# A change to a kernel

A Trainium2 kernel in raw Bass. Each change is traced through the code before it is run; then its result is given, and at the end why.

## The inputs

From the reference program:

~~~python
D_MODEL = 1024
BATCH = 1
SEQ = 512
DEPTH = 2
HEAD_DIM = 64
N_HEADS = D_MODEL // HEAD_DIM
N_MIXERS = 4
GROUP_HEADS = N_HEADS // N_MIXERS
GROUP_WIDTH = GROUP_HEADS * HEAD_DIM
D_FF = 4 * D_MODEL
NORM_EPS = 1e-6
Q_BLOCK = 128
NEG_INF = -1e30
FORCE = 1e30
TINY = 1e-30
N_BUCKETS = 32
MAX_DISTANCE = 128
N_BIAS_HEADS = 3 * GROUP_HEADS
MOBA_BLOCK = 256
MOBA_TOPK = 3
MOBA_Q_CHUNK = 64
NSA_KV_DIM = HEAD_DIM
CMP_LEN = 32
CMP_STRIDE = 16
CMP_HIDDEN = 256
SLC_LEN = 64
SLC_TOPN = 4
WINDOW = 512
DIFF_HALF = HEAD_DIM // 2
SPLIT_SIZES = ((GROUP_WIDTH,) * 3
               + (GROUP_WIDTH,) * 3
               + (GROUP_WIDTH,)
               + (NSA_KV_DIM,) * 6
               + (3 * GROUP_HEADS,)
               + (GROUP_WIDTH,) * 3)
D_IN = sum(SPLIT_SIZES)
D_FF_2 = 2816
D_POOL = 256
POOL_WINDOWS = (2, 4, 8, 16)
POOL_GROUP = D_POOL // len(POOL_WINDOWS)
D_CONV = 256
CONV_WIDTH = 3
NA_HEADS = 8
NA_HEAD_DIM = 64
D_NA = NA_HEADS * NA_HEAD_DIM
def setup_inputs(seed=0):
    out = dict(first_inputs(seed))
    for name, value in second_inputs(seed + 1).items():
        if name != "x":
            out[name + "_2"] = value
    return out
def setup_inputs(seed=0):
    import zlib
    import numpy as np
    out = dict(_drawn_inputs(seed))
    spreads = {}
    factors = {'cmp_pos_k': 23.094,
     'cmp_pos_v': 3.044,
     'diff_lambda': 15.2,
     'pool_scale_2': 3.249,
     'rpb_2': 64.0}
    for name, (base, spread) in spreads.items():
        noise = np.random.default_rng([zlib.crc32(name.encode()), seed]).standard_normal(out[name].shape)
        drawn = base * np.exp(spread * noise) if base else spread * noise
        out[name] = jnp.asarray(drawn.astype(out[name].dtype))
    for name, factor in factors.items():
        out[name] = (out[name] * factor).astype(out[name].dtype)
    return out
~~~

## The kernel

This version passes the check below. Parts that the changes do not touch are left out, as marked.

~~~python
import math
from collections import namedtuple
from contextlib import ExitStack
import numpy as np
import concourse.bass as bass
from concourse import mybir
ALU = mybir.AluOpType
ACT = mybir.ActivationFunctionType
AX = mybir.AxisListType
F32 = mybir.dt.float32
F32R = mybir.dt.float32r
P = 128
DEPTH = 2
SEQ = 512
D_MODEL = 1024
NT = SEQ // P
NC = D_MODEL // P
# ... lines 18 to 33 left out
DIFF_HALF = HEAD // 2
ALPHA = (2.0 * DEPTH) ** 0.25
POOL_WINDOWS = (2, 4, 8, 16)
GRID_W = 64
GRID_H = SEQ // GRID_W
NA_HEADS, NA_PAIRS = 8, 4
# ... lines 40 to 50 left out
PART = 8
PARTS1 = D_FF // P // PART
PARTS2 = (8, 8, 6)
assert sum(PARTS2) * P == D_FF2
SLOTS = 4
BLOCKS_AT = 12 * SEQ
PIECE = NC * P
R_ATT, R_OUT = 8, NC // SLOTS
R_UP, R_DOWN = PART // SLOTS, NC // SLOTS
ROUND_OUT = R_ATT
ROUND_MLP = ROUND_OUT + R_OUT
R_PART1 = R_UP + R_DOWN
ROUNDS1 = ROUND_MLP + PARTS1 * R_PART1
R_GU = [2 * n // SLOTS for n in PARTS2]
ROUNDS_FFN = sum(R_GU) + len(PARTS2) * R_DOWN
ROUND_NA = ROUNDS_FFN
NA_PIECES = 3 * NA_PAIRS + 8
ROUND_OUT2 = ROUND_NA + NA_PIECES // SLOTS
ROUND_FFN2 = ROUND_OUT2 + R_OUT
ROUNDS2 = ROUND_FFN2 + ROUNDS_FFN
ROUND_B2 = DEPTH * ROUNDS1
GP_SETUP = NC // 2
GP_MLP = 12 + NC
GP_PART1 = (PART + NC) // 2
GPS1 = GP_MLP + PARTS1 * GP_PART1
GP_FFN = sum(PARTS2) + len(PARTS2) * NC // 2
GP_NA = GP_FFN
GP_OUT2 = GP_NA + NA_PIECES // 2
GP_FFN2 = GP_OUT2 + NC // 2
GPS2 = GP_FFN2 + GP_FFN
GP_B2 = GP_SETUP + DEPTH * GPS1
SPLITS1, SPLITS2 = 1, 4
SPLIT_B2 = DEPTH * SPLITS1 + 1
ST_ATT, ST_MLP = range(2)
# ... lines 85 to 92 stand in the diff
NA_ORDER = ["v0", "q0", "k0"]
# ... lines 94 to 98 left out
STATS = 8
A_ORDER = ("c s w g p0 p1 C0 C1 v0 C2 C3 q0 C4 C5 k0 C6 C7 v1 "
           "q1 k1 v2 q2 k2 v3 q3 k3 v4 q4 k4 v5 q5 k5").split()
A_AT = {name: n for n, name in enumerate(A_ORDER)}
# ... lines 103 to 127 left out
    at, out = 0, {}
# ... lines 129 to 132 left out
CONST, CONST_W = columns(ident=P, ones=P, neg_rows=12, head_ones=P, strict=SEQ, cover=N_SLC, past=NT * N_SLC,
# ... lines 134 to 137 left out
def emit(nc, x_in, weights, const_in, bucket_in, par1_in, par2_in, table_in, rpb_in, out):
    with ExitStack() as ctx:
        def sb(name, shape, dtype=F32):
            return ctx.enter_context(nc.sbuf_tensor(name, shape, dtype))
        def sem(name):
            return ctx.enter_context(nc.semaphore(name))
        bias_rows = nc.dram_tensor("bias_rows", (12, SEQ + P), F32, kind="Internal").ap()
        bias_scratch = nc.dram_tensor("bias_scratch", (12, P, SEQ + P), F32, kind="Internal").ap()
        xT = sb("xT", [P, NC, SEQ])
        with ExitStack() as mixed_ctx:
            scaledH = mixed_ctx.enter_context(nc.sbuf_tensor("scaledH", [P, NC, SEQ], F32R))
        mixT = sb("mixT", [P, NC, SEQ])
        opH = sb("opH", [P, NC, SEQ], F32R)
        opL = sb("opL", [P, NC, SEQ], F32R)
        wraw = sb("wraw", [P, SLOTS, PIECE])
        wH = sb("wH", [P, SLOTS, PIECE], F32R)
        wL = sb("wL", [P, SLOTS, PIECE], F32R)
# ... lines 155 to 158 left out
            hidH = hidden_ctx.enter_context(nc.sbuf_tensor("hidH", [P, PART, SEQ], F32R))
            hidL = hidden_ctx.enter_context(nc.sbuf_tensor("hidL", [P, PART, SEQ], F32R))
# ... lines 161 to 164 left out
        with ExitStack() as scaled_ctx:
            scaled_ctx.enter_context(nc.sbuf_tensor("below_scaled", [P, 16 * SEQ], F32))
            scaledL = scaled_ctx.enter_context(nc.sbuf_tensor("scaledL", [P, NC, SEQ], F32R))
        big = sb("big", [P, 32 * SEQ])
        rows = sb("rows", [P, 2, SEQ])
# ... lines 170 to 174 left out
        def p2(name):
            return par2[:, PAR2[name][0]:PAR2[name][1]]
        ident, ones = c("ident"), c("ones")
        space = big[:, :].rearrange("p (f s) -> p f s", s=SEQ)
# ... lines 179 to 228 left out
        squares = space[:, 16:16 + NC, :]
        evac = space[:, 24:26, :]
# ... lines 231 to 236 stand in the diff
            assert place2[0] <= 1024
# ... lines 238 to 247 left out
        eps_norm, eps_ln, one_col = bit(1), bit(1), bit(1)
# ... lines 249 to 253 left out
        cmp_bias = sb("cmp_bias", [P, NT, HEADS, CMP_PAD])
        cmp_mask = sb("cmp_mask", [P, NT, HEADS, CMP_PAD])
# ... lines 256 to 261 stand in the diff
        acc = [bank("acc0"), bank("acc1")]
        scp = [bank("score0"), bank("score1")]
# ... lines 264 to 266 left out
        pieces_done = sem("pieces_done")
        evacuated = [sem("evacuated0"), sem("evacuated1")]
        const_rest = sem("const_rest")
# ... lines 270 to 276 stand in the diff
        pe_end, act_end, dve_end, pool_end = sem("pe_end"), sem("act_end"), sem("dve_end"), sem("pool_end")
        x_turned, vec_ready, vec_copied, tab_set, zeroed = (sem("x_turned"), sem("vec_ready"), sem("vec_copied"),
                                                            sem("tab_set"), sem("zeroed"))
        scaled_hi, scaled_lo, out_done = sem("scaled_hi"), sem("scaled_lo"), sem("out_done")
# ... lines 281 to 288 stand in the diff
        bias_loaded = [None if a is None else sem(f"bias_loaded{n}") for n, a in enumerate(stage_bias)]
# ... lines 290 to 311 left out
        def settle(eng, *waits):
            waits = [(s, eng.compute_val(value)) for s, value in waits]
            eng.wait_ge(const_loaded, 16)
            for s, value in waits:
                eng.wait_ge(s, value)
        def begin(eng, stage):
            settle(eng, *[(end, stage) for end in (pe_end, act_end, dve_end, pool_end)])
        def finish(eng, end):
            eng.drain().then_inc(end, 1)
# ... lines 321 to 356 left out
        def _(pe):
# ... lines 358 to 367 left out
            def group(j, rnd, gp, n=NC, hi=opH, lo=opL, ready=None):
                pe.wait_ge(evacuated[j % 2], gp + j // 2)
                product(j, rnd, acc[j % 2], n, hi, lo, ready)
            def four(rnd, gp, n=NC, hi=opH, lo=opL, ready=None):
                for j in range(SLOTS):
                    group(j, rnd, gp, n, hi, lo, ready if j == 0 else None)
            def down(rounds, gps, hids, n):
# ... lines 375 to 393 stand in the diff
                    pass
# ... lines 395 to 400 left out
            def three(accum, slot, w, k, first, last, hi=opH, lo=opL):
                pe.matmul(accum, wH[:, slot, w], hi[:, k, :], start=first, stop=False)
                pe.matmul(accum, wH[:, slot, w], lo[:, k, :], start=False, stop=False)
                return pe.matmul(accum, wL[:, slot, w], hi[:, k, :], start=False, stop=last)
            def attention(layer):
                at = layer * MAPS1
                done, gp = layer * (ROUNDS1 * SLOTS), layer * GPS1 + GP_SETUP
                def open_piece(name):
                    m = A_BANK[name]
# ... lines 410 to 426 stand in the diff
                        mm = three(to, slot, slice(k * P, (k + 1) * P), k, k == 0, k == NC - 1)
                        if k == NC - 1:
                            mm.then_inc(pieces_done, 1)
# ... lines 430 to 446 left out
                def compress(n):
                    slot = A_AT[f"C{n}"] % SLOTS
                    pe.wait_ge(split_done, done + (A_AT[f"C{n}"] + 1))
                    for k in range(per):
# ... lines 451 to 453 left out
                        to = scp[0][:, 0:CMP_HIDDEN]
                        pe.matmul(to, flatH[:, b], wH[:, slot, w], start=l == 0, stop=False)
# ... lines 456 to 462 stand in the diff
                    for t in range(NT):
# ... lines 464 to 620 left out
                rest_of(fill)
                rest_of(outs)
# ... lines 623 to 635 stand in the diff
                    mm = pe.matmul(accum, wL[:, slot, w], opH[:, k, :], start=False, stop=k == NC - 1)
                    if k == NC - 1:
                        mm.then_inc(pieces_done, 1)
                    if k in (2, 5, NC - 1):
                        yield
            def na_turn_values(layer, pair):
                pe.wait_ge(v_ready, layer * NA_PAIRS + (DEPTH * 6 + pair + 1))
# ... lines 643 to 649 stand in the diff
                gp = layer * GPS2 + (GP_B2 + GP_NA)
# ... lines 651 to 687 left out
# ... lines 688 to 695 stand in the diff
# ... lines 696 to 706 left out
                for i in range(2):
                    settle(pe, (pooled, layer * 2 + i + 1))
                    for g in range(2):
                        mm = pe.matmul(half_of(scp[i], g)[:, :], half_of(p2("pool_w"), g)[:, i * HEAD:(i + 1) * HEAD],
# ... lines 711 to 723 stand in the diff
                if k >= 2:
                    pe.wait_ge(evacuated[k % 2], k // 2)
# ... lines 726 to 740 left out
            with pe.Fori(0, DEPTH) as layer:
# ... lines 742 to 752 left out
                with pe.Fori(1, PARTS1) as part:
                    rounds = layer * ROUNDS1 + part * R_PART1 + ROUND_MLP
                    gps = layer * GPS1 + part * GP_PART1 + (GP_SETUP + GP_MLP)
# ... lines 756 to 776 stand in the diff
# ... lines 777 to 784 left out
        def _(act):
            def copy(to, src, scale=1.0):
                return act.activation(to, src, ACT.Copy, scale=scale)
            def power(rs, src, scale, eps, n_ready):
                act.activation(rs, src, ACT.Ln, scale=scale, bias=eps)
                act.drain()
                act.activation(rs, rs, ACT.Exp, scale=-0.5).then_inc(n_ready, 1)
            def op_high(src, k, n=None):
                if n is not None:
                    act.wait_ge(op_raw, n * NC + k + 1)
                copy(opH[:, k, :], src[:, k, :]).then_inc(op_hi, 1)
            def norm(n):
                act.wait_ge(summed, n + 1)
                power(rows[:, 0, :], scp[0][:, :], 1.0 / D_MODEL, eps_norm, rstd_ready)
# ... lines 799 to 816 stand in the diff
# ... lines 817 to 1003 left out
            def neighbourhood(layer):
# ... lines 1005 to 1055 left out
                for i in range(2):
# ... lines 1057 to 1063 stand in the diff
                    with act.Fori(0, r_gu) as r:
                        for j in range(2):
                            settle(act, (pieces_done, r * SLOTS + rounds * SLOTS + 2 * j + 1),
                                   *[(evacuated[1], r * 2 + count)][j:])
                            act.activation(evac[:, j, :], acc[0][:, :], ACT.Silu).then_inc(evacuated[0], 1)
# ... lines 1069 to 1075 stand in the diff
            act.preload_act_table_set("natural_log_exp_and_others")
            act.dma_start(bucket, bucket_in).then_inc(table_loaded, 16)
# ... lines 1078 to 1083 stand in the diff
                act.wait_ge(x_turned, k + 1)
                copy(xT[:, k, :], acc[0][:, :]).then_inc(evacuated[0], 1)
# ... lines 1086 to 1101 left out
            with act.Fori(0, DEPTH) as layer:
# ... lines 1103 to 1110 left out
                with act.Fori(0, PARTS1) as part:
                    gps = layer * GPS1 + part * GP_PART1 + (GP_SETUP + GP_MLP)
# ... lines 1113 to 1118 stand in the diff
            norm_high(DEPTH, xT)
            finish(act, act_end)
            with act.Fori(0, DEPTH) as layer:
                stage = layer * STAGES2 + ST_B2
# ... lines 1123 to 1132 stand in the diff
                              ).then_inc(rpb_loaded, 16)
                neighbourhood(layer)
# ... lines 1135 to 1148 stand in the diff
                copy(big[:, n * SEQ:(n + 1) * SEQ], acc[n % 2][:, :]).then_inc(out_copied, 1)
# ... lines 1150 to 1156 left out
        def _(dve):
            def split(rnd, slot):
                dve.wait_ge(w_loaded[slot], rnd * 16 + 32)
                dve.wait_ge(pieces_done, rnd * SLOTS + slot + 1)
                split_piece(slot)
            def split_piece(slot):
                dve.tensor_copy(wH[:, slot, :], wraw[:, slot, :])
# ... lines 1164 to 1199 stand in the diff
                g = gates[:, :, branch * HEADS:(branch + 1) * HEADS]
                return g.unsqueeze(3).to_broadcast([P, NT, HEADS, N_CMP])
            def attention(layer):
                at = layer * MAPS1
                gp = layer * GPS1 + GP_SETUP
# ... lines 1205 to 1551 left out
            def add_tile(rounds, r, j, scale):
                dve.wait_ge(pieces_done, r * SLOTS + rounds * SLOTS + j + 1)
                tile = r * SLOTS + j
                x = xT[:, tile, :] if isinstance(tile, int) else xT[:, bass.ds(tile, 1), :].rearrange("p a s -> p (a s)")
                if scale is None:
                    ins = dve.tensor_tensor(x, acc[j % 2][:, :], x, ALU.add)
                else:
                    ins = dve.scalar_tensor_tensor(x, x, scale, acc[j % 2][:, :], ALU.mult, ALU.add)
                ins.then_inc(evacuated[j % 2], 1)
            def add_out(rounds, scale=None):
                with dve.Fori(0, R_OUT) as r:
                    for j in range(SLOTS):
                        add_tile(rounds, r, j, scale)
                        split(r + rounds, j)
            def hidden_tile(a, tile):
                return a[:, bass.ds(tile, 1), :].rearrange("p a s -> p (a s)")
# ... lines 1568 to 1574 stand in the diff
                        for j in range(2):
                            split(r + rounds, 2 * j)
                            dve.wait_ge(silu_ready, silu + r * 2 + j + 1)
                            dve.wait_ge(pieces_done, r * SLOTS + rounds * SLOTS + 2 * j + 2)
                            dve.scalar_tensor_tensor(raw[:, j, :], acc[1][:, :], 0.5, evac[:, j, :], ALU.mult,
                                                     ALU.mult).then_inc(evacuated[1], 1)
                            dve.drain()
                            tile = r * 2 + j
                            dve.tensor_copy(hidden_tile(hidH, tile), raw[:, j, :])
# ... lines 1584 to 1590 stand in the diff
            dve.memset(eps_ln, LN_EPS)
# ... lines 1592 to 1606 left out
            with dve.Fori(0, DEPTH) as layer:
# ... lines 1608 to 1613 left out
                with dve.Fori(0, PARTS1) as part:
                    rounds = layer * ROUNDS1 + part * R_PART1 + ROUND_MLP
                    tiles = layer * (PARTS1 * PART) + part * PART
                    for j in range(PART):
# ... lines 1618 to 1621 left out
                        dve.scalar_tensor_tensor(evac[:, j % 2, :], acc[j % 2][:, :], 0.0, rows[:, 0, :],
                                                 ALU.max, ALU.mult).then_inc(evacuated[j % 2], 1)
                        dve.drain()
                        dve.tensor_tensor(raw[:, j % 2, :], evac[:, j % 2, :], evac[:, j % 2, :], ALU.mult)
                        split(rounds + j // SLOTS, j % SLOTS)
# ... lines 1627 to 1632 stand in the diff
            norm(2 * DEPTH, p1("final_norm"), xT, DEPTH * SPLITS1)
# ... lines 1634 to 1687 stand in the diff
# ... lines 1688 to 1712 left out
            finish(pool, pool_end)
# ... lines 1714 to 1720 stand in the diff
# ... lines 1721 to 1736 left out
                gps = layer * GPS1 + GP_SETUP
                for k in range(1, NC):
                    settle(pool, (chunk_squared, layer * NC + (k + 1)))
                    pool.tensor_tensor(stat, stat, chunk_squares[:, k % 2, :], ALU.add).then_inc(square_added, 1)
# ... lines 1741 to 1753 stand in the diff
                gp = layer * GPS2 + (GP_B2 + GP_NA)
                for pair in range(NA_PAIRS):
# ... lines 1756 to 1765 left out
                    if pair >= 2:
                        n = NA_AT[f"s{pair - 2}"]
# ... lines 1768 to 1777 stand in the diff
# ... lines 1778 to 1783 left out
        lo, hi = CONST[name]
# ... lines 1785 to 1822 left out
    at = np.concatenate([[0], np.cumsum(sizes)]).tolist()
# ... lines 1824 to 1850 left out
        for part in range(PARTS1):
# ... lines 1852 to 1856 left out
        def ffn(name):
            f0 = 0
            for n in PARTS2:
                for f in range(f0, f0 + n):
                    for part in ("gate", "up"):
                        put(g[f"{name}_w_{part}_2"][l][:, f * P:(f + 1) * P])
                for d in range(NC):
                    put(g[f"{name}_w_down_2"][l][f0 * P:(f0 + n) * P, d * P:(d + 1) * P])
                f0 += n
# ... lines 1866 to 1881 left out
        lo, hi = cols[name]
# ... lines 1883 to 1902 left out
        at = (RPB_PAD - 1 + (np.arange(NA_HEADS) * RPB_H * RPB_W)[None, :, None, None]
              + ((GRID_H - 1 - row)[:, None, None, None] + np.arange(GRID_H)[None, None, :, None]) * RPB_W
              - col[:, None, None, None] + np.arange(NA_REACH)[None, None, None, :])
# ... lines 1906 to 1934 left out
~~~

## The check

Each version is built for the chip and then run in the instruction-level simulator with its race detector on. The run must end, and the outputs must be finite and agree with the reference within bounds. A version can fail by a data race, a semaphore race, a deadlock, NaN or inf, wrong values, a read of memory that it has not written, or a refusal by the build. The simulator fills memory that was never written with NaN and refuses most reads of bytes that still belong to an earlier tile.

## Change 1, to the kernel above

~~~diff
--- before.py
+++ after.py
@@ -85,8 +85,8 @@
 STAGES1 = 2
 ST_FINAL = 1 + DEPTH * STAGES1
 ST_B2 = ST_FINAL + 1
-ST_FFN1, ST_LN0, ST_NA, ST_OUT2, ST_LN1, ST_FFN2, ST_LN2 = range(7)
-STAGES2 = 7
+ST_FFN1, ST_NA, ST_OUT2, ST_FFN2 = range(4)
+STAGES2 = 4
 ST_END = ST_B2 + DEPTH * STAGES2
 NA_UNITS = NA_PAIRS * NT
 NA_STEPS = NA_UNITS + 2
@@ -231,6 +231,8 @@
         raw = space[:, 26:28, :]
         chunk_squares = space[:, 28:30, :]
         stat = rows[:, 1, :]
+        square_sum, variance = space[:, 30, :], space[:, 31, :]
+        last_square = space[:, 30, :]
         place2 = [0]
         def bit(n):
             place2[0] += n
@@ -256,6 +258,8 @@
         pc = sb("pc", [P, NT, HEADS, CMP_PAD])
         pcg = sb("pcg", [P, NT, HEADS, CMP_PAD])
         beats = score[:, 0, :].rearrange("p (b n) -> p b n", b=2)
+        centre_row = sb("centre_row", [1, SEQ], F32R)
+        ones_row = sb("ones_row", [1, P], F32R)
         tab33 = sb("tab33", [N_BUCKETS + 1, 12])
         def bank(name):
             return ctx.enter_context(nc.psum_tensor(name, [P, SEQ], F32))
@@ -270,7 +274,12 @@
         const_loaded, x_loaded, table_loaded = sem("const_loaded"), sem("x_loaded"), sem("table_loaded")
         par_loaded, rpb_loaded = sem("par_loaded"), sem("rpb_loaded")
         split_done, high_done = sem("split_done"), sem("high_done")
-        op_raw, op_hi, op_lo, op_lo_pool = sem("op_raw"), sem("op_hi"), sem("op_lo"), sem("op_lo_pool")
+        op_raw, op_hi, op_lo = sem("op_raw"), sem("op_hi"), sem("op_lo")
+        last_squared, stat_full = sem("last_squared"), sem("stat_full")
+        centre_summed, centre_ready, centre_out, first_centred = (
+            sem("centre_summed"), sem("centre_ready"), sem("centre_out"), sem("first_centred"))
+        squares_added, ln_total, mean_squared, var_ready = (
+            sem("squares_added"), sem("ln_total"), sem("mean_squared"), sem("var_ready"))
         hid_ready, relu_ready = sem("hid_ready"), sem("relu_ready")
         bias_stored = sem("bias_stored")
         rows_stored, t5_loaded, stored = sem("rows_stored"), sem("t5_loaded"), sem("stored")
@@ -281,8 +290,8 @@
         squared, summed, rstd_ready = sem("squared"), sem("summed"), sem("rstd_ready")
         chunk_squared, square_added = sem("chunk_squared"), sem("square_added")
         stat_ready, ln_stat_ready = sem("stat_ready"), sem("ln_stat_ready")
-        ln_summed, centred, ln_squared, ln_var, ln_rstd, ln_scaled = (
-            sem("ln_summed"), sem("centred"), sem("ln_squared"), sem("ln_var"), sem("ln_rstd"), sem("ln_scaled"))
+        ln_summed, ln_squared, ln_var, ln_rstd, ln_scaled = (
+            sem("ln_summed"), sem("ln_squared"), sem("ln_var"), sem("ln_rstd"), sem("ln_scaled"))
         lam_dots, lam_exps = sem("lam_dots"), sem("lam_exps")
         v_ready = sem("v_ready")
         v_turned, v_copied = sem("v_turned"), sem("v_copied")
@@ -375,19 +384,48 @@
                 for r in range(R_DOWN):
                     four(r + rounds, r * 2 + gps, n, hidH, hidL,
                          (lambda k: (hid_ready, hids + k + 1)) if r == 0 else None)
-            def op_ready(n):
-                return lambda k: ((op_lo, op_lo_pool)[k % 2], n * (NC // 2) + (k // 2 + 1))
+            def first_pair(n, rnd, gp):
+                for j in range(2):
+                    pe.wait_ge(evacuated[j], gp)
+                    pe.wait_ge(split_done, rnd * SLOTS + (j + 1))
+                for k in range(NC):
+                    pe.wait_ge(op_hi, n * NC + (k + 1))
+                    w = slice(k * P, (k + 1) * P)
+                    for j in range(2):
+                        pe.matmul(acc[j][:, :], wH[:, j, w], opH[:, k, :], start=k == 0, stop=False)
+                        pe.matmul(acc[j][:, :], wL[:, j, w], opH[:, k, :], start=False, stop=False)
+                for j in range(2):
+                    for k in range(NC):
+                        pe.wait_ge(op_lo, n * NC + (k + 1))
+                        mm = pe.matmul(acc[j][:, :], wH[:, j, k * P:(k + 1) * P], opL[:, k, :],
+                                       start=False, stop=k == NC - 1)
+                    mm.then_inc(pieces_done, 1)
+            def centred_group(d, rounds, gp, n, hi, lo, m):
+                rnd, slot, accum = rounds + d // SLOTS, d % SLOTS, acc[d % 2][:, :]
+                pe.wait_ge(evacuated[d % 2], gp + d // 2)
+                pe.wait_ge(split_done, rnd * SLOTS + (slot + 1))
+                for k in range(n):
+                    w = slice(k * P, (k + 1) * P)
+                    pe.matmul(accum, wH[:, slot, w], hi[:, k, :], start=k == 0, stop=False)
+                    pe.matmul(accum, wH[:, slot, w], lo[:, k, :], start=False, stop=False)
+                    pe.matmul(accum, wL[:, slot, w], hi[:, k, :], start=False, stop=False)
+                    if d == 2 and k == n - 4:
+                        pe.wait_ge(evacuated[0], gp + 1)
+                        pe.matmul(scp[0][:, :], ones, xT[:, 0, :], start=True, stop=True).then_inc(centre_summed, 1)
+                if d == 2:
+                    pe.wait_ge(centre_ready, m + 1)
+                    pe.matmul(scp[1][:, :], ones_row[:, :], centre_row[:, :], start=True, stop=True
+                              ).then_inc(centre_out, 1)
+                pe.matmul(accum, ones_row[:, :], centre_row[:, :], start=False, stop=True).then_inc(pieces_done, 1)
             def norm(n):
-                settle(pe, (stat_ready, n))
+                settle(pe, (stat_full, n))
                 pe.matmul(scp[0][:, :], ones, stat, start=True, stop=True).then_inc(summed, 1)
                 finish(pe, pe_end)
-            def layer_norm(n):
-                settle(pe, (ln_stat_ready, n + 1))
+            def layer_norm(m):
+                settle(pe, (ln_total, m * 2 + 1))
                 pe.matmul(scp[0][:, :], ones, stat, start=True, stop=True).then_inc(ln_summed, 1)
-                for k in range(NC):
-                    pe.wait_ge(ln_squared, n * NC + k + 1)
-                    mm = pe.matmul(scp[1][:, :], ones, squares[:, k, :], start=k == 0, stop=k == NC - 1)
-                mm.then_inc(ln_var, 1)
+                settle(pe, (ln_total, m * 2 + 2))
+                pe.matmul(scp[1][:, :], ones, square_sum, start=True, stop=True).then_inc(ln_var, 1)
                 finish(pe, pe_end)
             def rest_of(fill):
                 for _ in fill:
@@ -410,17 +448,6 @@
                     pe.wait_ge(evacuated[m % 2], gp + m // 2)
                     pe.wait_ge(split_done, done + (A_AT[name] + 1))
                     return A_AT[name] % SLOTS, acc[m % 2][:, :]
-                def first_two(ready):
-                    c_slot, c_to = open_piece("c")
-                    s_slot, s_to = open_piece("s")
-                    for k in range(NC):
-                        pe.wait_ge(*ready(k))
-                        w = slice(k * P, (k + 1) * P)
-                        c_last = three(c_to, c_slot, w, k, k == 0, k == NC - 1)
-                        s_last = three(s_to, s_slot, w, k, k == 0, k == NC - 1)
-                        if k == NC - 1:
-                            c_last.then_inc(pieces_done, 1)
-                            s_last.then_inc(pieces_done, 1)
                 def piece(name):
                     slot, to = open_piece(name)
                     for k in range(NC):
@@ -456,7 +483,7 @@
                         pe.matmul(to, flatH[:, b], wL[:, slot, w], start=False, stop=False)
                         mm = pe.matmul(to, flatL[:, b], wH[:, slot, w], start=False, stop=l == CMP_LEN - 1)
                     mm.then_inc(pieces_done, 1)
-                first_two(op_ready(layer * SPLITS1))
+                first_pair(layer * SPLITS1, layer * ROUNDS1, gp)
                 rest_of(pieces(("w", "g", "p0", "p1")))
                 for i, name, to in ((1, "s", trp[0]), (2, "w", trp[1]), (3, "g", outp)):
                     landed(name)
@@ -623,13 +650,11 @@
                 for d in range(NC):
                     rest_of(out_group(d, MIX_ORDER[OUT_A:], d * OUT_B, OUT_A, 24 + NC + d))
                 finish(pe, pe_end)
-            def na_piece(layer, n, ready=None):
+            def na_piece(layer, n):
                 pe.wait_ge(evacuated[n % 2], layer * GPS2 + (GP_B2 + GP_NA + n // 2))
                 pe.wait_ge(split_done, layer * (ROUNDS2 * SLOTS) + ((ROUND_B2 + ROUND_NA) * SLOTS + n + 1))
                 slot, accum = n % SLOTS, acc[n % 2][:, :]
                 for k in range(NC):
-                    if ready is not None:
-                        pe.wait_ge(*ready(k))
                     w = slice(k * P, (k + 1) * P)
                     pe.matmul(accum, wH[:, slot, w], opH[:, k, :], start=k == 0, stop=False)
                     pe.matmul(accum, wH[:, slot, w], opL[:, k, :], start=False, stop=False)
@@ -643,7 +668,7 @@
                 for t in range(NT):
                     mm = pe.transpose(spare[:, t * P:(t + 1) * P], vT[:, t * P:(t + 1) * P], ident)
                 mm.then_inc(v_turned, 1)
-            def neighbourhood(layer, ready):
+            def neighbourhood(layer):
                 mb = layer * (2 * NA_UNITS) + DEPTH * MAPS1
                 nb = layer * (2 * NA_UNITS) + DEPTH * NORMS1
                 tb = layer * (2 * NA_UNITS) + DEPTH * TRS1
@@ -688,8 +713,8 @@
                 def fills():
                     for n in range(3, NA_PIECES):
                         yield from na_piece(layer, n)
-                for n in range(3):
-                    rest_of(na_piece(layer, n, ready if n == 0 else None))
+                first_pair(layer * SPLITS2 + SPLIT_B2, layer * ROUNDS2 + (ROUND_B2 + ROUND_NA), gp)
+                rest_of(na_piece(layer, 2))
                 na_turn_values(layer, 0)
                 fill = fills()
                 for i in range(NA_STEPS):
@@ -711,13 +736,24 @@
                                        half_of(side[:, i, :], g), start=True, stop=True)
                     mm.then_inc(pool_mm, 1)
                 finish(pe, pe_end)
-            def ffn(split, rounds, gps, hids):
+            def ffn(split, rounds, gps, hids, m):
                 for part, (r_gu, n) in enumerate(zip(R_GU, PARTS2)):
-                    with pe.Fori(0, r_gu) as r:
-                        four(r + rounds, r * 2 + gps, ready=op_ready(split) if part == 0 else None)
-                    down(rounds + r_gu, gps + n, hids, n)
+                    if part == 0:
+                        first_pair(split, rounds, gps)
+                        for j in range(2, SLOTS):
+                            group(j, rounds, gps)
+                    with pe.Fori(1 if part == 0 else 0, r_gu) as r:
+                        four(r + rounds, r * 2 + gps)
+                    if part == len(PARTS2) - 1:
+                        for d in range(NC):
+                            if d < 2:
+                                group(d, rounds + r_gu, gps + n, n, hidH, hidL,
+                                      (lambda k: (hid_ready, hids + k + 1)) if d == 0 else None)
+                            else:
+                                centred_group(d, rounds + r_gu, gps + n, n, hidH, hidL, m)
+                    else:
+                        down(rounds + r_gu, gps + n, hids, n)
                     rounds, gps, hids = rounds + r_gu + R_DOWN, gps + n + NC // 2, hids + n
-                finish(pe, pe_end)
             pe.wait_ge(const_loaded, 16)
             pe.wait_ge(x_loaded, 16)
             for k in range(NC):
@@ -756,21 +792,20 @@
                     with pe.Fori(0, R_UP) as r:
                         four(r + rounds, r * 2 + gps, NC, scaledH, scaledL)
                     down(rounds + R_UP, gps + PART // 2, layer * (PARTS1 * PART) + part * PART, PART)
-                finish(pe, pe_end)
-                norm(layer * 2 + 2)
+                norm(layer + 1)
             with pe.Fori(0, DEPTH) as layer:
                 stage = layer * STAGES2 + ST_B2
                 rounds, gps = layer * ROUNDS2 + ROUND_B2, layer * GPS2 + GP_B2
                 hids = layer * (2 * sum(PARTS2)) + DEPTH * PARTS1 * PART
-                ffn(layer * SPLITS2 + (SPLIT_B2 - 1), rounds, gps, hids)
+                ffn(layer * SPLITS2 + (SPLIT_B2 - 1), rounds, gps, hids, layer * 3)
                 layer_norm(layer * 3)
-                neighbourhood(layer, op_ready(layer * SPLITS2 + SPLIT_B2))
-                with pe.Fori(0, R_OUT) as r:
-                    four(rounds + r + ROUND_OUT2, gps + r * 2 + GP_OUT2,
-                         ready=op_ready(layer * SPLITS2 + (SPLIT_B2 + 1)))
-                finish(pe, pe_end)
+                neighbourhood(layer)
+                first_pair(layer * SPLITS2 + (SPLIT_B2 + 1), rounds + ROUND_OUT2, gps + GP_OUT2)
+                for d in range(2, NC):
+                    centred_group(d, rounds + ROUND_OUT2, gps + GP_OUT2, NC, opH, opL, layer * 3 + 1)
                 layer_norm(layer * 3 + 1)
-                ffn(layer * SPLITS2 + (SPLIT_B2 + 2), rounds + ROUND_FFN2, gps + GP_FFN2, hids + sum(PARTS2))
+                ffn(layer * SPLITS2 + (SPLIT_B2 + 2), rounds + ROUND_FFN2, gps + GP_FFN2, hids + sum(PARTS2),
+                    layer * 3 + 2)
                 layer_norm(layer * 3 + 2)
             begin(pe, ST_END)
             for n in range(2 * NT):
@@ -799,18 +834,27 @@
             def norm_high(at, to):
                 for k in range(NC):
                     op_high(to, k, at)
-            def layer_norm(n):
+            def centred_squares(m, gp):
+                act.wait_ge(centre_summed, m + 1)
+                copy(centre_row[:, :], scp[0][0:1, :], -1.0 / P).then_inc(centre_ready, 1)
                 for k in range(NC):
-                    act.wait_ge(centred, n * NC + k + 1)
-                    act.activation(squares[:, k, :], xT[:, k, :], ACT.Square).then_inc(ln_squared, 1)
-                act.wait_ge(ln_var, n + 1)
-                power(rows[:, 0, :], scp[1][:, :], 1.0 / D_MODEL, eps_ln, ln_rstd)
-            def shift(n, which):
+                    if k < 2:
+                        act.wait_ge(first_centred, m + 1)
+                    else:
+                        settle(act, (evacuated[k % 2], gp + (k // 2 + 1)), (squares_added, m * (NC - 1) + (k - 1)))
+                    act.activation(chunk_squares[:, k % 2, :], xT[:, k, :], ACT.Square).then_inc(ln_squared, 1)
+            def layer_norm(m, at, which):
+                act.wait_ge(ln_summed, m + 1)
+                act.activation(variance, scp[0][:, :], ACT.Square, scale=1.0 / D_MODEL).then_inc(mean_squared, 1)
+                act.wait_ge(var_ready, m + 1)
+                power(rows[:, 0, :], variance, 1.0, eps_ln, ln_rstd)
+                biases = [p2("ln_b")[:, which * NC + k:which * NC + k + 1] for k in range(NC)]
                 for k in range(NC):
-                    act.wait_ge(ln_scaled, n * NC + k + 1)
-                    bias = p2("ln_b")[:, which * NC + k:which * NC + k + 1]
-                    act.activation(opH[:, k, :], xT[:, k, :], ACT.Identity, bias=bias)
-                    act.activation(xT[:, k, :], xT[:, k, :], ACT.Identity, bias=bias).then_inc(op_hi, 1)
+                    act.wait_ge(ln_scaled, m * NC + k + 1)
+                    act.activation(opH[:, k, :], xT[:, k, :], ACT.Identity, bias=biases[k]).then_inc(op_hi, 1)
+                for k in range(NC):
+                    act.wait_ge(op_lo, at * NC + k + 1)
+                    act.activation(xT[:, k, :], xT[:, k, :], ACT.Identity, bias=biases[k])
                 finish(act, act_end)
             def load_t5(to, head, heads, loaded):
                 act.dma_start(to, bass.AP(bias_scratch.tensor, head * (P * (SEQ + P)) + (P - 1),
@@ -1057,7 +1101,7 @@
                     act.wait_ge(pool_mm, layer * 2 + i + 1)
                     act.activation(mixT[:, i, :], scp[i][:, :], ACT.Copy, scale=p2("pool_scale")[:, i:i + 1])
                 finish(act, act_end)
-            def ffn(stage, rounds, count):
+            def ffn(stage, rounds, count, m, at, which):
                 begin(act, stage)
                 act.preload_act_table(ACT.Silu)
                 for r_gu, n in zip(R_GU, PARTS2):
@@ -1069,7 +1113,8 @@
                             act.drain().then_inc(silu_ready, 1)
                     rounds, count = rounds + r_gu + R_DOWN, count + n + NC // 2
                 act.preload_act_table_set("natural_log_exp_and_others")
-                finish(act, act_end)
+                centred_squares(m, count - NC // 2)
+                layer_norm(m, at, which)
             def load_par1(layer):
                 act.dma_start(par1[:, :], par1_in[bass.ds(layer, 1)].rearrange("o p n -> p (o n)")
                               ).then_inc(par_loaded, 16)
@@ -1078,6 +1123,7 @@
             act.dma_start(tab33[0:N_BUCKETS, :], table_in).then_inc(table_loaded, 16)
             load_par1(0)
             act.wait_ge(const_loaded, 16)
+            copy(ones_row[:, :], ones[0:1, :])
             act.wait_ge(zeroed, 1)
             copy(tab33[N_BUCKETS:N_BUCKETS + 1, :], c("neg_rows")[N_BUCKETS:N_BUCKETS + 1, :]).then_inc(tab_set, 1)
             for k in range(0, NC, 2):
@@ -1113,6 +1159,8 @@
                     for j in range(PART):
                         settle(act, (evacuated[j % 2], gps + (j // 2 + 1)))
                         act.activation(hidH[:, j, :], evac[:, j % 2, :], ACT.Square).then_inc(relu_ready, 1)
+                settle(act, (evacuated[1], layer * GPS1 + (GPS1 + GP_SETUP)))
+                act.activation(last_square, xT[:, NC - 1, :], ACT.Square).then_inc(last_squared, 1)
                 finish(act, act_end)
             begin(act, ST_FINAL)
             norm(2 * DEPTH)
@@ -1123,10 +1171,8 @@
                 begin(act, stage + ST_FFN1)
                 act.dma_start(par2[:, :], par2_in[bass.ds(layer, 1), :, 0:PAR2_W].rearrange("o p n -> p (o n)")
                               ).then_inc(par_loaded, 16)
-                ffn(stage + ST_FFN1, layer * ROUNDS2 + ROUND_B2, layer * GPS2 + GP_B2)
-                begin(act, stage + ST_LN0)
-                layer_norm(layer * 3)
-                shift(layer * 3, 0)
+                ffn(stage + ST_FFN1, layer * ROUNDS2 + ROUND_B2, layer * GPS2 + GP_B2,
+                    layer * 3, layer * SPLITS2 + SPLIT_B2, 0)
                 begin(act, stage + ST_NA)
                 act.dma_start(rpb_raw.rearrange("p h r k -> p (h r k)"),
                               par2_in[bass.ds(layer, 1), :, PAR2_W:PAR2_W + raw_size].rearrange("o p n -> p (o n)")
@@ -1135,14 +1181,10 @@
                 begin(act, stage + ST_OUT2)
                 for k in range(NC):
                     op_high(mixT, k)
-                finish(act, act_end)
-                begin(act, stage + ST_LN1)
-                layer_norm(layer * 3 + 1)
-                shift(layer * 3 + 1, 1)
-                ffn(stage + ST_FFN2, layer * ROUNDS2 + (ROUND_B2 + ROUND_FFN2), layer * GPS2 + (GP_B2 + GP_FFN2))
-                begin(act, stage + ST_LN2)
-                layer_norm(layer * 3 + 2)
-                shift(layer * 3 + 2, 2)
+                centred_squares(layer * 3 + 1, layer * GPS2 + (GP_B2 + GP_OUT2))
+                layer_norm(layer * 3 + 1, layer * SPLITS2 + (SPLIT_B2 + 2), 1)
+                ffn(stage + ST_FFN2, layer * ROUNDS2 + (ROUND_B2 + ROUND_FFN2), layer * GPS2 + (GP_B2 + GP_FFN2),
+                    layer * 3 + 2, layer * SPLITS2 + (SPLIT_B2 + 3), 2)
             begin(act, ST_END)
             for n in range(2 * NT):
                 act.wait_ge(out_turned, n + 1)
@@ -1164,36 +1206,71 @@
                 dve.drain()
                 dve.tensor_tensor(wL[:, slot, :], wraw[:, slot, :], wH[:, slot, :].bitcast(F32), ALU.subtract
                                   ).then_inc(split_done, 1)
-            def chunk_low(src, n, k):
-                settle(dve, (op_hi, n * NC + k + 1))
-                dve.tensor_tensor(opL[:, k, :], src[:, k, :], opH[:, k, :].bitcast(F32), ALU.subtract
-                                  ).then_inc(op_lo, 1)
-            def op_low(src, n):
-                for k in range(0, NC, 2):
-                    chunk_low(src, n, k)
+            def low_parts(src, n):
+                for k in range(NC):
+                    settle(dve, (op_hi, n * NC + k + 1))
+                    dve.tensor_tensor(opL[:, k, :], src[:, k, :], opH[:, k, :].bitcast(F32), ALU.subtract
+                                      ).then_inc(op_lo, 1)
             def norm(n, gain, to, at):
                 dve.wait_ge(rstd_ready, n + 1)
                 for k in range(NC):
                     dve.scalar_tensor_tensor(to[:, k, :], xT[:, k, :], gain[:, k:k + 1], rows[:, 0, :],
                                              ALU.mult, ALU.mult).then_inc(op_raw, 1)
-                    if k % 2 == 0 and k > 0:
-                        chunk_low(to, at, k - 2)
-                chunk_low(to, at, NC - 2)
-            def layer_norm(n, which, at):
-                dve.wait_ge(ln_summed, n + 1)
+                low_parts(to, at)
+            def add_centred(rounds, m, scale):
+                for d in range(NC):
+                    add_tile(rounds, d // SLOTS, d % SLOTS, scale)
+                    if d == 2:
+                        dve.drain()
+                        dve.wait_ge(centre_out, m + 1)
+                        for k in range(2):
+                            ins = dve.tensor_tensor(xT[:, k, :], scp[1][:, :], xT[:, k, :], ALU.add)
+                        ins.then_inc(first_centred, 1)
+                    if d == 3:
+                        add_square(m, 2)
+                    if d < NC - 1:
+                        split(rounds + d // SLOTS, d % SLOTS)
+                    if d == 2:
+                        dve.wait_ge(ln_squared, m * NC + 2)
+                        dve.tensor_tensor(square_sum, chunk_squares[:, 0, :], chunk_squares[:, 1, :], ALU.add
+                                          ).then_inc(squares_added, 2)
+                    if 3 <= d < NC - 1:
+                        add_square(m, d)
+                dve.drain()
+                dve.wait_ge(ln_stat_ready, m + 1)
+                dve.tensor_tensor(stat, stat, xT[:, NC - 1, :], ALU.add).then_inc(ln_total, 1)
+                add_square(m, NC - 1, ln_total)
+            def add_square(m, k, done=None):
+                dve.drain()
+                dve.wait_ge(ln_squared, m * NC + (k + 1))
+                dve.tensor_tensor(square_sum, square_sum, chunk_squares[:, k % 2, :], ALU.add
+                                  ).then_inc(done or squares_added, 1)
+            def layer_norm(m, which, at):
+                gains = [p2("ln_g")[:, which * NC + k:which * NC + k + 1] for k in range(NC)]
+                biases = [p2("ln_b")[:, which * NC + k:which * NC + k + 1] for k in range(NC)]
+                def centre(k):
+                    dve.scalar_tensor_tensor(xT[:, k, :], scp[0][:, :], -1.0 / D_MODEL, xT[:, k, :], ALU.mult, ALU.add)
+                def scale(k):
+                    dve.scalar_tensor_tensor(xT[:, k, :], xT[:, k, :], gains[k], rows[:, 0, :], ALU.mult, ALU.mult
+                                             ).then_inc(ln_scaled, 1)
+                dve.wait_ge(mean_squared, m + 1)
+                centre(0)
+                dve.wait_ge(ln_var, m + 1)
+                dve.scalar_tensor_tensor(variance, scp[1][:, :], 1.0 / D_MODEL, variance, ALU.mult, ALU.subtract
+                                         ).then_inc(var_ready, 1)
+                for k in (1, 2):
+                    centre(k)
+                dve.drain()
+                dve.wait_ge(ln_rstd, m + 1)
                 for k in range(NC):
-                    dve.scalar_tensor_tensor(xT[:, k, :], scp[0][:, :], -1.0 / D_MODEL, xT[:, k, :],
-                                             ALU.mult, ALU.add).then_inc(centred, 1)
-                dve.drain()
-                dve.wait_ge(ln_rstd, n + 1)
+                    scale(k)
+                    if k + 3 < NC:
+                        centre(k + 3)
+                        dve.drain()
                 for k in range(NC):
-                    dve.scalar_tensor_tensor(xT[:, k, :], xT[:, k, :],
-                                             p2("ln_g")[:, which * NC + k:which * NC + k + 1], rows[:, 0, :],
-                                             ALU.mult, ALU.mult).then_inc(ln_scaled, 1)
-                    if k % 2 and k > 1:
-                        chunk_low(xT, at, k - 3)
-                chunk_low(xT, at, NC - 2)
-                finish(dve, dve_end)
+                    settle(dve, (op_hi, at * NC + k + 1))
+                    dve.scalar_tensor_tensor(opL[:, k, :], xT[:, k, :], biases[k], opH[:, k, :].bitcast(F32),
+                                             ALU.add, ALU.subtract).then_inc(op_lo, 1)
             def t5_cols(a, hh, t):
                 return a[:, hh, SEQ - (t + 1) * P:SEQ]
             def gates_of(branch):
@@ -1568,7 +1645,7 @@
             def hidden_low(tile, value):
                 dve.tensor_tensor(hidden_tile(hidL, tile), value, hidden_tile(hidH, tile).bitcast(F32), ALU.subtract
                                   ).then_inc(hid_ready, 1)
-            def ffn(stage, rounds, silu):
+            def ffn(stage, rounds, silu, m, which, at, par_at=None):
                 begin(dve, stage)
                 for part, (r_gu, n) in enumerate(zip(R_GU, PARTS2)):
                     with dve.Fori(0, r_gu) as r:
@@ -1584,7 +1661,14 @@
                             dve.drain()
                             hidden_low(tile, raw[:, j, :])
                             split(r + rounds, 2 * j + 1)
-                    add_out(rounds + r_gu, ALPHA if part == 0 else None)
+                    if part < len(PARTS2) - 1:
+                        add_out(rounds + r_gu, ALPHA if part == 0 else None)
+                    else:
+                        add_centred(rounds + r_gu, m, None)
+                        if par_at is not None:
+                            dve.wait_ge(par_loaded, par_at)
+                        layer_norm(m, which, at)
+                        split(rounds + r_gu + 1, SLOTS - 1)
                     rounds, silu = rounds + r_gu + R_DOWN, silu + n
                 finish(dve, dve_end)
             dve.memset(eps_norm, NORM_EPS)
@@ -1627,6 +1711,9 @@
                         dve.wait_ge(relu_ready, tiles + j + 1)
                         hidden_low(j, raw[:, j % 2, :])
                     add_out(rounds + R_UP)
+                dve.wait_ge(stat_ready, layer * 2 + 2)
+                dve.wait_ge(last_squared, layer + 1)
+                dve.tensor_tensor(stat, stat, last_square, ALU.add).then_inc(stat_full, 1)
                 finish(dve, dve_end)
             begin(dve, ST_FINAL)
             dve.wait_ge(par_loaded, 16 * (DEPTH + 1))
@@ -1634,54 +1721,40 @@
             finish(dve, dve_end)
             with dve.Fori(0, DEPTH) as layer:
                 stage = layer * STAGES2 + ST_B2
-                ffn(stage + ST_FFN1, layer * ROUNDS2 + ROUND_B2, layer * (2 * sum(PARTS2)))
-                begin(dve, stage + ST_LN0)
-                dve.wait_ge(par_loaded, layer * 16 + 16 * (DEPTH + 2))
-                layer_norm(layer * 3, 0, layer * SPLITS2 + SPLIT_B2)
+                ffn(stage + ST_FFN1, layer * ROUNDS2 + ROUND_B2, layer * (2 * sum(PARTS2)),
+                    layer * 3, 0, layer * SPLITS2 + SPLIT_B2, layer * 16 + 16 * (DEPTH + 2))
                 begin(dve, stage + ST_NA)
                 neighbourhood(layer)
                 begin(dve, stage + ST_OUT2)
-                op_low(mixT, layer * SPLITS2 + (SPLIT_B2 + 1))
-                add_out(layer * ROUNDS2 + (ROUND_B2 + ROUND_OUT2), ALPHA)
+                low_parts(mixT, layer * SPLITS2 + (SPLIT_B2 + 1))
+                out_rounds = layer * ROUNDS2 + (ROUND_B2 + ROUND_OUT2)
+                add_centred(out_rounds, layer * 3 + 1, ALPHA)
+                layer_norm(layer * 3 + 1, 1, layer * SPLITS2 + (SPLIT_B2 + 2))
+                split(out_rounds + 1, SLOTS - 1)
                 finish(dve, dve_end)
-                begin(dve, stage + ST_LN1)
-                layer_norm(layer * 3 + 1, 1, layer * SPLITS2 + (SPLIT_B2 + 2))
                 ffn(stage + ST_FFN2, layer * ROUNDS2 + (ROUND_B2 + ROUND_FFN2),
-                    layer * (2 * sum(PARTS2)) + sum(PARTS2))
-                begin(dve, stage + ST_LN2)
-                layer_norm(layer * 3 + 2, 2, layer * SPLITS2 + (SPLIT_B2 + 3))
+                    layer * (2 * sum(PARTS2)) + sum(PARTS2), layer * 3 + 2, 2, layer * SPLITS2 + (SPLIT_B2 + 3))
         @block.gpsimd
         def _(pool):
-            def add_chunks(gp, ready, squared):
-                for k in range(NC):
+            def add_squares(gp):
+                for k in range(NC - 1):
                     settle(pool, (evacuated[k % 2], gp + (k // 2 + 1)))
                     pool.drain()
-                    if squared:
-                        to = stat if k == 0 else chunk_squares[:, k % 2, :]
-                        pool.tensor_tensor(to, xT[:, k, :], xT[:, k, :], ALU.mult)
-                        pool.drain()
-                        if k > 0:
-                            pool.tensor_tensor(stat, stat, to, ALU.add)
-                    elif k > 0:
-                        pool.tensor_tensor(stat, xT[:, 0, :] if k == 1 else stat, xT[:, k, :], ALU.add)
-                pool.drain().then_inc(ready, 1)
-            def stat_stage(stage, gp, ready, squared):
+                    to = stat if k == 0 else chunk_squares[:, k % 2, :]
+                    pool.tensor_tensor(to, xT[:, k, :], xT[:, k, :], ALU.mult)
+                    pool.drain()
+                    if k > 0:
+                        pool.tensor_tensor(stat, stat, to, ALU.add)
+                pool.drain().then_inc(stat_ready, 1)
+            def add_centred(stage, m, gp):
                 begin(pool, stage)
-                add_chunks(gp, ready, squared)
-                finish(pool, pool_end)
-            def out_stage(stage, n, gp, ready, squared):
-                begin(pool, stage)
-                op_low(mixT, n)
-                add_chunks(gp, ready, squared)
-                finish(pool, pool_end)
-            def op_low(src, n):
-                for k in range(1, NC, 2):
-                    settle(pool, (op_hi, n * NC + k + 1))
-                    pool.tensor_tensor(opL[:, k, :], src[:, k, :], opH[:, k, :].bitcast(F32), ALU.subtract
-                                       ).then_inc(op_lo_pool, 1)
-            def low_stage(stage, src, n):
-                begin(pool, stage)
-                op_low(src, n)
+                settle(pool, (first_centred, m + 1))
+                pool.tensor_tensor(stat, xT[:, 0, :], xT[:, 1, :], ALU.add)
+                for k in range(2, NC - 1):
+                    settle(pool, (evacuated[k % 2], gp + (k // 2 + 1)))
+                    pool.drain()
+                    pool.tensor_tensor(stat, stat, xT[:, k, :], ALU.add)
+                pool.drain().then_inc(ln_stat_ready, 1)
                 finish(pool, pool_end)
             def window_means(i):
                 border = max(POOL_WINDOWS)
@@ -1714,7 +1787,7 @@
             with pool.Fori(0, DEPTH) as layer:
                 stage = layer * STAGES1 + 1
                 begin(pool, stage + ST_ATT)
-                op_low(mixT, layer * SPLITS1)
+                settle(pool, (rstd_ready, layer * 2 + 1))
                 pool.memset(blkL[:, :, :].bitcast(F32), 0.0).then_inc(low_cleared, 1)
                 at = layer * MAPS1
                 settle(pool, (sel_done, layer + 1))
@@ -1741,13 +1814,14 @@
                     pool.drain()
                 pool.drain().then_inc(stat_ready, 1)
                 finish(pool, pool_end)
-                stat_stage(stage + ST_MLP, gps + (GPS1 - NC // 2), stat_ready, True)
-            low_stage(ST_FINAL, xT, DEPTH * SPLITS1)
+                begin(pool, stage + ST_MLP)
+                add_squares(gps + (GPS1 - NC // 2))
+                finish(pool, pool_end)
+            finish(pool, pool_end)
             with pool.Fori(0, DEPTH) as layer:
                 stage = layer * STAGES2 + ST_B2
                 gps = layer * GPS2 + GP_B2
-                stat_stage(stage + ST_FFN1, gps + (GP_FFN - NC // 2), ln_stat_ready, False)
-                low_stage(stage + ST_LN0, xT, layer * SPLITS2 + SPLIT_B2)
+                add_centred(stage + ST_FFN1, layer * 3, gps + (GP_FFN - NC // 2))
                 begin(pool, stage + ST_NA)
                 settle(pool, (rpb_loaded, layer * 16 + 16))
                 mb = layer * (2 * NA_UNITS) + DEPTH * MAPS1
@@ -1768,10 +1842,8 @@
                         settle(pool, (evacuated[n % 2], gp + (n // 2 + 1)))
                         window_means(pair - 2)
                 finish(pool, pool_end)
-                out_stage(stage + ST_OUT2, layer * SPLITS2 + (SPLIT_B2 + 1), gps + GP_OUT2, ln_stat_ready, False)
-                low_stage(stage + ST_LN1, xT, layer * SPLITS2 + (SPLIT_B2 + 2))
-                stat_stage(stage + ST_FFN2, gps + (GPS2 - NC // 2), ln_stat_ready, False)
-                low_stage(stage + ST_LN2, xT, layer * SPLITS2 + (SPLIT_B2 + 3))
+                add_centred(stage + ST_OUT2, layer * 3 + 1, gps + GP_OUT2)
+                add_centred(stage + ST_FFN2, layer * 3 + 2, gps + (GPS2 - NC // 2))
 def _bucket(n):
     exact = N_BUCKETS // 2
     nf = np.maximum(n, 1).astype(np.float32)
~~~

### Trace

1. The diff in order.
 - Constants: `STAGES2` 7 to 4.
 - Buffers: `square_sum`/`last_square` on `space` slot 30, `variance` on slot 31; new `centre_row` [1,512] and `ones_row` [1,128], both F32R.
 - Semaphores: `op_lo_pool` and `centred` go; twelve or so arrive.
 - PE: `first_pair`, `centred_group`, new `norm`/`layer_norm`; per-chunk ready waits go; a `finish` before `norm` goes.
 - ACT: `centred_squares`, `layer_norm` with the shift, `last_square`.
 - DVE: `low_parts`, `add_centred`, `add_square`, new `layer_norm`; last split postponed.
 - Pool: loses `op_low`, gains `add_centred`, `add_squares`, a bare `finish` for the final stage.

2. Stage counts in the second block. Per layer PE finishes in `layer_norm`, `neighbourhood`, `layer_norm`, `layer_norm`: 4. ACT: ffn's `layer_norm`, neighbourhood, OUT2's `layer_norm`, ffn: 4. DVE: ffn, neighbourhood (its end is left out), OUT2, ffn: 4. Pool: `add_centred`, NA, `add_centred` twice: 4. These agree with `STAGES2 = 4`.

3. Stage counts in the first block. `ST_B2` = 1+2·2+1 = 6. Pool: setup 1, two per layer, one final: 6. PE prints one finish in attention and one in `norm(layer + 1)` per layer: 4, so two must come from the left-out setup. Does PE stop at 5, so that `begin(act, 6)` never returns while PE waits for Silu's `evacuated`? The setup lines are left out. `norm(n)` is a function with its own finish; ACT's `norm(n)` waits `summed` n+1, and the in-loop PE calls start at 1, so a call `norm(0)` in setup fits, besides a setup finish for stage 1. That makes 2+4 = 6. Pool's new `settle(pool, (rstd_ready, layer * 2 + 1))` also fits a PE end that does not itself cover the norm's read. The count is open on the print, and this is the main risk.

4. `first_pair`. j=0,1 wait `evacuated[j] >= gp` and `split_done >= rnd*4+j+1`. The two open groups sit in acc[0] and acc[1], different banks, so neither start flag clears the other's bits; the Trainium skill's PSUM page puts the zero region at one bank. Low products follow per j, and `pieces_done` rises for j=0 and then j=1. `op_lo` is now incremented by DVE alone, NC per split, so `n*NC+(k+1)` is exact. In ffn part 0, groups 2 and 3 finish round 0 and `Fori(1, r_gu)` continues with R_GU = 4. In attention, slots 0 and 1 are c and s in `A_ORDER`. Numbering closes.

5. `centred_group` at d=2. It waits `evacuated[0] >= gp+1` (chunk 0 added), writes scp[0] with chunk 0's sum at k=n-4 (k=2 for n=6, k=4 for n=8), ACT turns row 0 into -sum/128 in `centre_row`, and PE waits `centre_ready`, writes scp[1], then closes accum with the K=1 product. `ones_row` is written by ACT after `const_loaded`, and ACT's later `centre_ready` follows that copy. Both operands are F32R; shapes give [128,512]. The inserted scp matmuls use other banks than acc[0].

6. Deadlock at d=2? DVE needs `pieces_done` for d=2; PE needs ACT's `centre_ready`; ACT needs only `centre_summed`, after Silu or `op_high`. No edge returns to DVE beyond chunk 0's addition. DVE then waits `centre_out`, adds scp[1] to chunks 0 and 1 after a drain, and signals `first_centred`. PE's read of chunk 0 came before `centre_out`. Chunks 2 to 7 get the same row through their accumulators, with `scale` applied only to x, so all chunks shift by one value per token, which LayerNorm removes.

7. Squares. ACT k=0,1 wait `first_centred`; DVE adds the pair and raises `squares_added` by 2. k=2 needs 7m+1; k=4 needs 7m+3, met after `add_square(2)` has read half 0; k=7 needs 7m+6, after `add_square(5)`. Increments per m: 2 plus k=2..6 = 7; k=7 goes to `ln_total`. `ln_squared` rises 8 per m. ACT k=3 waits `evacuated[1] >= gp+2`, which DVE's d=3 tile gives before `add_square(m, 3)`. No cycle. `count - NC // 2` after the ACT loops is the base of the last down part, the same as pool's `gps + (GP_FFN - NC//2)`.

8. Splits. `split(rnd, slot)` prepares slot of round rnd+1. Inside `add_centred` all but (rounds+1, 3) are done. After it `split_done` is (rounds+2)·4+3; the next round's slots 0 to 2 are there, and slot 3 comes after DVE's `layer_norm`, which waits only on ACT and on earlier PE sums. Both callers print that split.

9. `stat`. Pool builds chunks 0 to 6, drains into `ln_stat_ready`; DVE drains, adds chunk 7, `ln_total` 2m+1; PE sums into scp[0]. `square_sum` gets 2m+2, then scp[1]. scp[0] was last read by ACT before `centre_ready`, scp[1] by DVE before this add. DVE's reads of scp[0] wait for `mean_squared`, so ACT and DVE never meet in that bank. `variance` is mean squared, then scp[1]/D minus it, signalled by `var_ready`: legal with one PSUM input, and the prior centring limits cancellation.

10. DVE `layer_norm` pipeline. Centres 0, 1, 2, drain, `ln_rstd`; scale(0), centre(3), drain; scale(4) follows the drain after centre(4); scale(7) follows centre(7), drained at k=4. ACT writes opH from xT plus bias; DVE forms opL as xT + bias - opH; ACT writes xT only after `op_lo` for that chunk. Does DVE need a drain before reading scaled xT? `op_hi` follows `ln_scaled` of that chunk, so the write has completed. ACT's bias reads follow DVE's `par_loaded` wait through `ln_scaled`.

11. Next use of the banks and of xT. After LN, PE touches scp only after `first_pair` has waited for `op_lo`, behind DVE's last scp[0] read. xT is next changed by DVE after `begin` on the following stage, which holds for ACT's finish. Chunk squares of the next m begin after ACT has passed `ln_summed`, itself after `ln_total`; k=7's add is followed by `ln_var` before `var_ready`. These close.

12. First block's tail. Pool squares chunks 0 to 6; ACT squares chunk 7 after `evacuated[1]` reaches `layer*GPS1 + GPS1 + GP_SETUP`, the layer's total; DVE waits `stat_ready` 2·layer+2 and `last_squared`, adds, `stat_full`; PE waits layer+1. Next layer, pool overwrites `stat` only past `rstd_ready` 2·layer+1, behind PE's read of `stat`. Slot 30 is beyond `chunk_squares` (28, 29) and beyond the aliased `scaledL` (slots 16 to 23). ACT's `begin` covers later reuse.

13. Space grows by 2,048+512 bytes per partition; the total cannot be formed. The dozen or so added semaphores cannot be counted against the 256 on the core, of which some are reserved.

14. Weighing. Every printed handoff closes. The riskiest new access is DVE's rewrite of xT chunks 0 and 1 while PE, ACT and pool also use them; `dve.wait_ge(centre_out, m + 1)` and `first_centred` order it. The residual doubt is PE's end count from the left-out setup, which would be a deadlock if short by one. The forecast is a pass.

Verdict before the run: it passes the check (chance of passing: 72 in 100).

### Result

The version passed the check.

## Why change 1 passed

A near version deadlocked:

~~~text
DeadlockException: Deadlock detected!
simulate(): machine quiescent with 7 timeline(s) still parked — deadlock:
  Core 0: ACT waits for DVE, DVE waits for ACT.
  The program has branches, so an instruction said to be still to come may never run.
  Core 0: ACT is stuck at I-10371 (Activation, kernel.py:845): squares_added (Sem124) is 16 and must be >= 17. DVE I-12946 (TensorTensor, kernel.py:1235) adds 2 on each pass of its loop, and DVE is stuck in that loop at I-14515; 17 more instructions would add to it.
[cut]
~~~

From that version to this one:

~~~diff
--- before.py
+++ after.py
@@ -842,5 +842,5 @@
                         act.wait_ge(first_centred, m + 1)
                     else:
-                        settle(act, (evacuated[k % 2], gp + (k // 2 + 1)), (squares_added, m * NC + (k - 1)))
+                        settle(act, (evacuated[k % 2], gp + (k // 2 + 1)), (squares_added, m * (NC - 1) + (k - 1)))
                     act.activation(chunk_squares[:, k % 2, :], xT[:, k, :], ACT.Square).then_inc(ln_squared, 1)
             def layer_norm(m, at, which):
~~~

The easiest place to break is the count on `squares_added`. DVE raises it by 2 for the first pair and by 1 for each of k = 2 to 6, which is 7 per `m`. The square of k = 7 goes to `ln_total` through `add_square(m, NC - 1, ln_total)`. ACT's wait must therefore step by 7, as in `(squares_added, m * (NC - 1) + (k - 1))`.

The near version had `m * NC + (k - 1)`, a step of 8. At `m` = 1 and k = 2 it asked for 9, and 7 + 2 = 9 was there, so one unit of slack hid the error. At `m` = 2 and k = 2 it asked for 17. DVE had given 14 + 2 = 16, and its next addition, `add_square(m, 2)`, waits `ln_squared` for the square that ACT was holding back. The message says exactly this: `squares_added` is 16 and must be >= 17, with ACT and DVE waiting on each other. The right bound there is 14 + 1 = 15.

The deciding rule comes from the code: for a semaphore that is never reset or lowered, a wait's stride per pass must equal the increments made per pass if it is to wait for the same increment in every pass. `ln_squared` does rise 8 per `m`, so its `m * NC` bounds are right.

On a chip. No chip run of this version is shown, and a pass in the simulator leaves that open.

The trace in hindsight. The forecast was right. Step 7 decided it: it counts 7 increments per `m` and tests k = 2, 4 and 7 against them, the count that the near version missed.

Step 1's "twelve or so arrive" is false, and step 13's "dozen or so added semaphores" repeats it: the printed hunks add ten and remove two.

Step 3 rested on left-out setup lines and guessed a `norm(0)` call. The pass shows that PE's end count does not block `begin`, but not how the setup reaches it. Step 13's space total was also left open; the build accepted it.

To carry over. When one item of a loop is signalled on a different semaphore, recount the increments per pass and check the wait's stride at the third pass too, since a first increment of 2 can hide an error of one at the second.
